# A change to a kernel

A Trainium2 kernel in Tile. Each change is traced through the code before it is run; then its result is given, and at the end why.

## The inputs

From the reference program:

~~~python
D_MODEL = 1024
BATCH = 1
SEQ = 512
DEPTH = 1
MEM_LEN = 256
MOBA_HEADS = 8
MOBA_HEAD_DIM = 64
MOBA_BLOCK = 256
MOBA_TOPK = 3
FOX_HEADS = 8
FOX_HEAD_DIM = 64
MEM_HEADS = 4
MEM_HEAD_DIM = 128
Q_BLOCK = 128
ROPE_THETA = 500000.0
ROPE_FRACTION_DIV = 4
N_BRANCHES = 3
D_FF = ((-((-8 * D_MODEL) // 3)) + 255) // 256 * 256
NORM_EPS = 1e-6
MOBA_WIDTH = MOBA_HEADS * MOBA_HEAD_DIM
FOX_WIDTH = FOX_HEADS * FOX_HEAD_DIM
MEM_WIDTH = MEM_HEADS * MEM_HEAD_DIM
IN_SIZES = (MOBA_WIDTH,) * 3 + (FOX_WIDTH,) * 3 + (FOX_HEADS, MEM_WIDTH) + (D_MODEL,) * N_BRANCHES
D_IN = sum(IN_SIZES)
kernel_name = "hybrid_moba_fox_memory_layer"
_drawn_inputs = setup_inputs
def setup_inputs(seed: int = 0) -> dict:
    key = jax.random.key(seed)
    ks = jax.random.split(key, 24)
    L = DEPTH
    def normal(k, shape, scale):
        return jax.random.normal(k, shape, jnp.float32) * scale
    def gain(k, shape):
        return 1.0 + 0.1 * jax.random.normal(k, shape, jnp.float32)
    return {
        "x": normal(ks[0], (BATCH, SEQ, D_MODEL), 1.0),
        "mem": normal(ks[1], (BATCH, MEM_LEN, D_MODEL), 1.0),
        "g_mix": gain(ks[2], (L, D_MODEL)),
        "w_in": normal(ks[3], (L, D_MODEL, D_IN), D_MODEL ** -0.5),
        "b_forget": 4.0 + 0.5 * jax.random.normal(ks[4], (L, FOX_HEADS), jnp.float32),
        "g_q_moba": gain(ks[5], (L, MOBA_HEAD_DIM)),
        "g_k_moba": gain(ks[6], (L, MOBA_HEAD_DIM)),
        "g_q_fox": gain(ks[7], (L, FOX_HEAD_DIM)),
        "g_k_fox": gain(ks[8], (L, FOX_HEAD_DIM)),
        "g_q_mem": gain(ks[9], (L, MEM_HEAD_DIM)),
        "g_k_mem": gain(ks[10], (L, MEM_HEAD_DIM)),
        "g_mem": gain(ks[11], (L, D_MODEL)),
        "w_mem_kv": normal(ks[12], (L, D_MODEL, 2 * MEM_WIDTH), D_MODEL ** -0.5),
        "w_br_moba": normal(ks[13], (L, MOBA_WIDTH, D_MODEL), MOBA_WIDTH ** -0.5),
        "w_br_fox": normal(ks[14], (L, FOX_WIDTH, D_MODEL), FOX_WIDTH ** -0.5),
        "w_br_mem": normal(ks[15], (L, MEM_WIDTH, D_MODEL), MEM_WIDTH ** -0.5),
        "w_out": normal(ks[16], (L, D_MODEL, D_MODEL), D_MODEL ** -0.5),
        "g_ffn": gain(ks[17], (L, D_MODEL)),
        "w_gate": normal(ks[18], (L, D_MODEL, D_FF), D_MODEL ** -0.5),
        "w_up": normal(ks[19], (L, D_MODEL, D_FF), D_MODEL ** -0.5),
        "w_down": normal(ks[20], (L, D_FF, D_MODEL), D_FF ** -0.5),
    }
def setup_inputs(seed=0):
    import zlib
    import numpy as np
    out = dict(_drawn_inputs(seed))
    spreads = {}
    factors = {'g_q_moba': 5.983,
     'g_k_moba': 5.891,
     'g_q_fox': 4.584,
     'g_k_fox': 4.977,
     'g_q_mem': 8.0,
     'g_k_mem': 8.0,
     'g_mem': 6.234}
    for name, (base, spread) in spreads.items():
        noise = np.random.default_rng([zlib.crc32(name.encode()), seed]).standard_normal(out[name].shape)
        drawn = base * np.exp(spread * noise) if base else spread * noise
        out[name] = jnp.asarray(drawn.astype(out[name].dtype))
    for name, factor in factors.items():
        out[name] = (out[name] * factor).astype(out[name].dtype)
    return out
~~~

## The kernel

This version passes the check below.

~~~python
from collections import deque
from contextlib import ExitStack
import numpy as np
import concourse.bass as bass
import concourse.tile as tile
from concourse import mybir
from concourse._compat import with_exitstack
from concourse.masks import make_identity
F32 = mybir.dt.float32
F32R = mybir.dt.float32r
AF = mybir.ActivationFunctionType
OP = mybir.AluOpType
AX = mybir.AxisListType
P = 128
S = 512
NT = S // P
M = 256
MT = M // P
D = 1024
KD = D // P
DFF = 2816
KF = DFF // P
EPS = 1e-6
BIG = 1e30
SLOT = 1056
NSLOT = 47
Q_M, K_M, V_M, Q_F, K_F, V_F, Q_C, A_M, A_F, A_C = (
    0, 512, 1024, 1536, 2048, 2560, 3080, 3592, 4616, 5640)
PASSES = ((0, 0), (0, 1), (1, 0))
def f32(ap):
    return ap.bitcast(F32)
@with_exitstack
def hybrid_layer(ctx, tc, rope, x, mem, g_mix, w_in, b_forget, g_q_moba, g_k_moba, g_q_fox,
                 g_k_fox, g_q_mem, g_k_mem, g_mem, w_mem_kv, w_br_moba, w_br_fox, w_br_mem,
                 w_out, g_ffn, w_gate, w_up, w_down, out):
    nc = tc.nc
    act, dve, pool, pe = nc.scalar, nc.vector, nc.gpsimd, nc.tensor
    consts = ctx.enter_context(tc.tile_pool(name="consts", bufs=1))
    U = ctx.enter_context(tc.tile_pool(name="u", bufs=1))
    small = ctx.enter_context(tc.tile_pool(name="small", bufs=6))
    psum = ctx.enter_context(tc.tile_pool(name="psum", bufs=1, space=bass.MemoryType.PSUM))
    dram = ctx.enter_context(tc.tile_pool(name="dram", bufs=1, space=bass.MemoryType.DRAM))
    ctx.enter_context(tc.manual_schedule())
    def slot(name, dt=F32):
        return U.tile([P, SLOT], dt, name=name, tag="u", bufs=NSLOT)
    table = [None]
    def use_table(name):
        if table[0] != name:
            act.preload_act_table_set(name)
            table[0] = name
    halves = {}
    def half_slot(name):
        t = halves.pop(name, None)
        if t is not None:
            return t[:, 512:1024]
        halves[name] = t = slot(name)
        return t[:, :512]
    BANKS = {"m": 3, "a": 5}
    def bank(tag):
        return psum.tile([P, 512], F32, name="ps_" + tag, tag=tag, bufs=BANKS[tag])
    def sm(name, w, bufs=6):
        return small.tile([P, w], F32, name=name, tag=name, bufs=bufs)
    def dsrc(t, offset, pattern):
        return bass.AP(tensor=t.tensor, offset=t.offset + offset, ap=pattern)
    pieces = []
    def plan_cols(w, rows, ncols, col, width):
        for k in range(0, rows // P, 4):
            pieces.append((dsrc(w, k * P * ncols + col, [[ncols, P], [P * ncols, 4], [1, width]]),
                           4, width))
    DIN = w_in.shape[2]
    for c in (0, 256):
        plan_cols(w_mem_kv, D, 1024, c, 256)
    for c in (512, 768):
        plan_cols(w_mem_kv, D, 1024, c, 256)
    for c in (0, 256):
        plan_cols(w_in, D, DIN, Q_C + c, 256)
    def plan_gates(a, wb, chunks):
        for c in chunks:
            plan_cols(w_in, D, DIN, a + 256 * c, 256)
            plan_cols(wb, 512, D, 256 * c, 256)
    for b in (Q_M, K_M, V_M):
        plan_cols(w_in, D, DIN, b, 256)
    plan_gates(A_C, w_br_mem, (0, 1))
    for b in (Q_M, K_M, V_M):
        plan_cols(w_in, D, DIN, b + 256, 256)
    plan_gates(A_C, w_br_mem, (2, 3))
    plan_cols(w_in, D, DIN, V_F + 256, 264)
    plan_cols(w_in, D, DIN, Q_F + 256, 256)
    plan_cols(w_in, D, DIN, K_F + 256, 256)
    plan_gates(A_M, w_br_moba, (0, 1))
    for b in (Q_F, K_F, V_F):
        plan_cols(w_in, D, DIN, b, 256)
    plan_gates(A_M, w_br_moba, (2, 3))
    plan_gates(A_F, w_br_fox, (0, 1, 2, 3))
    for c in range(0, D, 256):
        plan_cols(w_out, D, D, c, 256)
    for c in range(0, DFF, 256):
        plan_cols(w_gate, D, DFF, c, 256)
        plan_cols(w_up, D, DFF, c, 256)
    for k in range(KF):
        pieces.append((dsrc(w_down, k * P * D, [[D, P], [1, D]]), 1, D))
    raws, split = {}, {}
    st = {"load": 0, "split": 0, "take": 0}
    RAW_AHEAD = 3
    def load_next():
        i = st["load"]
        if i >= len(pieces):
            return
        src, nk, w = pieces[i]
        r = slot("w_raw")
        dst = r[:, :nk * w] if nk == 1 else r[:, :nk * w].rearrange("p (k c) -> p k c", k=nk)
        nc.sync.dma_start(dst, src)
        raws[i] = r
        st["load"] += 1
    def split_next():
        i = st["split"]
        if i >= len(pieces):
            return
        _, nk, w = pieces[i]
        n = nk * w
        if i not in split:
            split[i] = slot("w_hi", F32R), slot("w_lo", F32R)
            c = slice(0, n // 2)
        else:
            c = slice(n // 2, n)
        r, (hi, lo) = raws[i], split[i]
        act.activation(hi[:, c], r[:, c], AF.Copy)
        pend.append(lambda: dve.tensor_tensor(lo[:, c], r[:, c], f32(hi[:, c]), op=OP.subtract))
        if c.start:
            run_pend()
            raws.pop(i)
            split[i] = tuple(t[:, :n].rearrange("p (k c) -> p k c", k=nk) for t in (hi, lo))
            st["split"] += 1
            load_next()
    def take(n):
        while st["split"] < st["take"] + n:
            split_next()
        run_pend()
        got = [split.pop(st["take"] + j) for j in range(n)]
        st["take"] += n
        return got
    side = deque()
    deferred = []
    pace = {"credit": 0.0, "ns": 0, "n": 0}
    QUANTUM = 1300
    AHEAD = 2
    pend = []
    def run_pend():
        for fn in pend:
            fn()
        pend.clear()
    def run_due():
        due = [d for d in deferred if d[0] <= 1]
        deferred[:] = [[d[0] - 1, d[1]] for d in deferred if d[0] > 1]
        for d in due:
            d[1]()
    def tick():
        if st["split"] < st["take"] + AHEAD:
            split_next()
        run_due()
        if side:
            pace["credit"] += side[0][0]
            while pace["credit"] >= 1 and side:
                pace["credit"] -= 1
                side.popleft()[1]()
        if not side:
            pace["credit"] = 0.0
        run_pend()
    def mm(ps, lhsT, rhs, n, start, stop):
        if pace["ns"] >= QUANTUM:
            pace["ns"] = 0
            tick()
        pe.matmul(ps, lhsT, rhs, start=start, stop=stop)
        pace["ns"] += n * 0.42
    def flush_side():
        while side:
            side.popleft()[1]()
            run_due()
            run_pend()
        for _ in range(2):
            run_due()
            run_pend()
    def beside(steps, rate):
        side.extend((rate, fn) for fn in steps)
    def later(n, fn):
        deferred.append([n, fn])
    def evac_split(hi, lo, src, scale=None, late=False):
        if scale is None:
            act.activation(hi, src, AF.Copy)
            def low():
                dve.tensor_tensor(lo, src, f32(hi), op=OP.subtract)
        else:
            act.activation(hi, src, AF.Copy, scale=scale)
            def low():
                dve.scalar_tensor_tensor(lo, src, scale, f32(hi), op0=OP.mult, op1=OP.subtract)
        if late:
            pend.append(low)
        else:
            low()
    def rsqrt(ss, inv_n, w, delay=0):
        v, y0, a, r = sm("rv", 16), sm("ry", 16), sm("ra", 16), sm("rr", 16)
        v, y0, a, r = v[:, :w], y0[:, :w], a[:, :w], r[:, :w]
        def estimate():
            dve.tensor_scalar(v, ss, inv_n, EPS, op0=OP.mult, op1=OP.add)
            use_table("natural_log_exp_and_others")
            act.activation(a, v, AF.Ln)
            act.activation(y0, a, AF.Exp, scale=-0.5)
        def newton():
            dve.tensor_tensor(a, y0, y0, op=OP.mult)
            dve.scalar_tensor_tensor(a, a, -0.5, v, op0=OP.mult, op1=OP.mult)
            dve.scalar_tensor_tensor(r, a, 1.5, y0, op0=OP.add, op1=OP.mult)
        if delay:
            later(delay, estimate)
            later(delay + 1, newton)
        else:
            estimate()
            newton()
        return r
    use_table("natural_log_exp_and_others")
    grow_mem = consts.tile([8, P], F32, name="grow_mem")
    nc.scalar.dma_start(grow_mem, g_mem.rearrange("o (k p) -> (o k) p", p=P))
    mem_h, x_t = [], []
    def load_mem(half):
        r = slot("mem_h")
        v = r[:, :1024].rearrange("p (t d) -> p t d", t=MT)
        nc.sync.dma_start(v, mem[0, :, half * 512:(half + 1) * 512].rearrange("(t p) d -> p t d", p=P))
        mem_h.append(v)
    def load_x():
        r = slot("x_t")
        t = len(x_t)
        nc.sync.dma_start(r[:, :D], x[0, t * P:(t + 1) * P, :])
        x_t.append(r)
    load_mem(0)
    load_next()
    load_mem(1)
    for _ in range(3):
        load_next()
    load_x()
    ident = consts.tile([P, P], F32, name="ident")
    make_identity(nc, ident)
    NG = 22
    GMIX, GFFN, GQF, GQM, GQC, GKF, GKM, GKC = 0, 8, 16, 17, 18, 19, 20, 21
    grow = consts.tile([NG, P], F32, name="grow")
    nc.sync.dma_start(grow[0:8], g_mix.rearrange("o (k p) -> (o k) p", p=P))
    nc.sync.dma_start(grow[8:16], g_ffn.rearrange("o (k p) -> (o k) p", p=P))
    for r, g in ((GQF, g_q_fox), (GQM, g_q_moba), (GKF, g_k_fox), (GKM, g_k_moba)):
        nc.sync.dma_start(grow[r:r + 1].rearrange("o (a d) -> o a d", a=2),
                            dsrc(g, 0, [[64, 1], [0, 2], [1, 64]]))
    nc.sync.dma_start(grow[GQC:GQC + 1], g_q_mem)
    nc.sync.dma_start(grow[GKC:GKC + 1], g_k_mem)
    load_x()
    rope_t = consts.tile([P, NT, 32], F32, name="rope_t")
    nc.gpsimd.dma_start(rope_t, rope)
    grot = consts.tile([P, 2, 16], F32, name="grot")
    nc.gpsimd.dma_start(grot[:, 0], dsrc(g_q_moba, 0, [[0, P], [1, 16]]))
    nc.gpsimd.dma_start(grot[:, 1], dsrc(g_k_moba, 0, [[0, P], [1, 16]]))
    bfor = consts.tile([P, 8], F32, name="bfor")
    nc.gpsimd.dma_start(bfor, dsrc(b_forget, 0, [[0, P], [1, 8]]))
    mz = consts.tile([P, 512], F32, name="mz")
    pool.memset(mz, 0.0)
    pool.affine_select(mz[:, 384:512], mz[:, 384:512], pattern=[[-1, P]], compare_op=OP.is_ge,
                       fill=BIG, base=0, channel_multiplier=1)
    gcol_mem = consts.tile([P, 8], F32, name="gcol_mem")
    gcol = consts.tile([P, NG], F32, name="gcol")
    cg = consts.tile([P, 2, NT, 16], F32, name="cg")
    sg = consts.tile([P, 2, NT, 16], F32, name="sg")
    tp = bank("a")
    pe.transpose(tp[:, :8], grow_mem, ident[:8, :8])
    dve.tensor_copy(gcol_mem, tp[:, :8])
    mhT = []
    def turn_mem(half):
        banks = [bank("a"), bank("a")]
        mslots = [slot("mhT", F32R) for _ in range(2)]
        for b in range(2):
            for kk in range(2):
                for t in range(MT):
                    k = 2 * b + kk
                    pe.transpose(banks[b][:, kk * 256 + t * P:kk * 256 + (t + 1) * P],
                                 mem_h[half][:, t, k * P:(k + 1) * P], ident)
        for kk in range(2):
            for b in range(2):
                k = 4 * half + 2 * b + kk
                hi, lo = (mslots[b][:, kk * 512 + o:kk * 512 + o + 256] for o in (0, 256))
                evac_split(hi, lo, banks[b][:, kk * 256:(kk + 1) * 256], gcol_mem[:, k:k + 1])
        for b in range(2):
            for kk in range(2):
                mhT.append(tuple(mslots[b][:, kk * 512 + o:kk * 512 + o + 256] for o in (0, 256)))
    def mem_rms():
        ssp, ssm = sm("ssp", 4, 1), sm("ssm", 2, 1)
        for t in range(MT):
            for half in range(2):
                sq = half_slot("sqm")
                act.activation(sq, mem_h[half][:, t, :], AF.Square,
                               accum_out=ssp[:, 2 * t + half:2 * t + half + 1])
        dve.tensor_reduce(ssm, ssp.rearrange("p (t a) -> p t a", a=2), axis=AX.X, op=OP.add)
        return rsqrt(ssm, 1.0 / D, 2)
    def small_gains():
        tg = bank("a")
        pe.transpose(tg[:, :NG], grow, ident[:NG, :NG])
        dve.tensor_copy(gcol, tg[:, :NG])
        for a in (0, 64):
            dve.memset(gcol[a:a + 16, GQM:GQM + 1], 1.0)
            dve.memset(gcol[a:a + 16, GKM:GKM + 1], 1.0)
        dve.tensor_scalar(gcol[:, GQF:GQM + 1], gcol[:, GQF:GQM + 1], -(64.0 ** -0.5), None, op0=OP.mult)
        dve.tensor_scalar(gcol[:, GQC:GQC + 1], gcol[:, GQC:GQC + 1], -(128.0 ** -0.5), None, op0=OP.mult)
        for j in range(2):
            g = grot[:, j:j + 1, :].to_broadcast([P, NT, 16])
            pool.tensor_tensor(cg[:, j], rope_t[:, :, 0:16], g, op=OP.mult)
            for a in (0, 8):
                g8 = grot[:, j:j + 1, 8 - a:16 - a].to_broadcast([P, NT, 8])
                pool.tensor_tensor(sg[:, j, :, a:a + 8], rope_t[:, :, 16 + a:24 + a], g8, op=OP.mult)
    def tok_group(lhs, t, W, n, tag="m"):
        ps = bank(tag)
        nk = len(lhs)
        for k in range(nk):
            for a, b in PASSES:
                mm(ps[:, :n], lhs[k][a][:, t * P:(t + 1) * P], W[k // 4][b][:, k % 4, :n], n,
                   (k == 0 and (a, b) == PASSES[0]), (k == nk - 1 and (a, b) == PASSES[-1]))
        return ps
    def mem_groups(first=False):
        ps = [bank("m"), bank("m")]
        for half in range(2):
            W = take(1)[0]
            for t in range(MT):
                for k in range(4 * half, 4 * half + 4):
                    for a, b in PASSES:
                        mm(ps[t][:, :256], mhT[k][a][:, t * P:(t + 1) * P], W[b][:, k % 4, :], 256,
                           (k == 0 and (a, b) == PASSES[0]), (k == KD - 1 and (a, b) == PASSES[-1]))
                if first and half == 0 and t == 0:
                    turn_mem(1)
        return ps
    def head_chunk(lhs, ntok, d, kind, gc, dst, blk0, scale=None, lag=8, pre=None):
        if lhs is not None:
            W = take(2)
        nh = 256 // d
        raw = slot("raw")
        ss = sm("ss", 16, 4)
        for t in range(ntok):
            ps = tok_group(lhs, t, W, 256) if lhs is not None else pre[t]
            r = raw[:, t * 256:(t + 1) * 256]
            if scale is None:
                act.activation(r, ps[:, :256], AF.Copy)
            else:
                act.activation(r, ps[:, :256], AF.Copy, scale=scale[:, t:t + 1])
            sq = small.tile([P, 256], F32, name="sq", tag="sq", bufs=2)
            act.activation(sq, r, AF.Square)
            pend.append(lambda t=t, sq=sq: dve.tensor_reduce(
                ss[:, t * nh:(t + 1) * nh], sq.rearrange("p (h d) -> p h d", h=nh),
                axis=AX.X, op=OP.add))
            if t == ntok - 1:
                w = ntok * nh
                rs = rsqrt(ss[:, :w], 1.0 / d, w, 2)
                def norm(t0, t1):
                    n = (t1 - t0) * nh
                    r3 = raw[:, t0 * 256:t1 * 256].rearrange("p (g d) -> p g d", d=d)
                    pool.tensor_tensor(r3, r3, rs[:, t0 * nh:t1 * nh, None].to_broadcast([P, n, d]),
                                       op=OP.mult)
                def rotate():
                    j = 0 if gc == GQM else 1
                    r4 = raw[:, :ntok * 256].rearrange("p (t h d) -> p t h d", t=ntok, h=nh)
                    tmp = small.tile([P, ntok, nh, 16], F32, name="rtmp", tag="rtmp", bufs=2)
                    for a in (0, 8):
                        pool.tensor_tensor(
                            tmp[:, :, :, a:a + 8], r4[:, :, :, 8 - a:16 - a],
                            sg[:, j, :, None, a:a + 8].to_broadcast([P, ntok, nh, 8]), op=OP.mult)
                    pool.tensor_tensor(r4[:, :, :, :16], r4[:, :, :, :16],
                                       cg[:, j, :, None, :].to_broadcast([P, ntok, nh, 16]), op=OP.mult)
                    pool.tensor_tensor(r4[:, :, :, :16], r4[:, :, :, :16], tmp, op=OP.add)
                later(4, lambda: norm(0, 2))
                if ntok == NT:
                    later(5, lambda: norm(2, 4))
                if kind == "rope":
                    later(6, rotate)
                def turn_pair(blk):
                    tb = bank("a")
                    for tt in range(ntok):
                        pe.transpose(tb[:, tt * P:(tt + 1) * P],
                                     raw[:, tt * 256 + blk * P:tt * 256 + (blk + 1) * P], ident)
                    g = gcol[:, gc:gc + 1]
                    if gc in (GQM, GQF):
                        o = slot("qT", F32R)
                        dst[blk0 + blk] = o
                        o2 = [(o[:, 0:512], o[:, 0:512]), (o[:, 512:1024], o[:, 512:1024])]
                    else:
                        ks = [slot("kT", F32R), slot("kT", F32R)]
                        dst[blk0 + blk] = ks
                        o2 = [(k[:, 0:512], k[:, 512:1024]) for k in ks]
                    for h, (hi, lo) in enumerate(o2):
                        r = slice(64 * h, 64 * h + 64)
                        act.activation(hi[r], tb[r], AF.Copy, scale=g[r])
                    for h, (hi, lo) in enumerate(o2):
                        r = slice(64 * h, 64 * h + 64)
                        q = slice(64 - 64 * h, 128 - 64 * h)
                        dve.scalar_tensor_tensor(lo[q if gc in (GQM, GQF) else r], tb[r], g[r],
                                                 f32(hi[r]), op0=OP.mult, op1=OP.subtract)
                    if gc not in (GQM, GQF):
                        def double():
                            nc.gpsimd.dma_start(ks[0][64:128, :1024], ks[0][0:64, :1024])
                            nc.gpsimd.dma_start(ks[1][0:64, :1024], ks[1][64:128, :1024])
                        later(1, double)
                def turn(blk):
                    if d == 64:
                        return turn_pair(blk)
                    tb = bank("a")
                    w = ntok * P
                    for tt in range(ntok):
                        pe.transpose(tb[:, tt * P:(tt + 1) * P],
                                     raw[:, tt * 256 + blk * P:tt * 256 + (blk + 1) * P], ident)
                    o = slot("qkT", F32R)
                    evac_split(o[:, :w], o[:, w:2 * w], tb[:, :w], gcol[:, gc:gc + 1])
                    dst[blk0 + blk] = (o[:, :w], o[:, w:2 * w])
                later(lag, lambda: turn(0))
                later(lag + 1, lambda: turn(1))
    QC, KC, VC = {}, {}, {}
    QM, KM, VM = {}, {}, {}
    QF, KF_, VF = {}, {}, {}
    hT = []
    def prep_x(t):
        ssx = sm("ssx", 1, 4)
        junk = slot("junk")
        act.activation(junk[:, :D], x_t[t][:, :D], AF.Square, accum_out=ssx)
        r = rsqrt(ssx, 1.0 / D, 1)
        pool.tensor_scalar(x_t[t][:, :D], x_t[t][:, :D], r, 1.0, op0=OP.mult, op1=OP.mult)
    def turn_x(k):
        tb = bank("a")
        for t in range(NT):
            pe.transpose(tb[:, t * P:(t + 1) * P], x_t[t][:, k * P:(k + 1) * P], ident)
        o = slot("hT", F32R)
        evac_split(o[:, :512], o[:, 512:1024], tb, gcol[:, GMIX + k:GMIX + k + 1])
        hT.append((o[:, :512], o[:, 512:1024]))
    def idle():
        pass
    beside([idle] * 4 + [lambda: prep_x(0), lambda: prep_x(1), small_gains, idle, idle,
                         lambda: prep_x(2), lambda: prep_x(3), idle]
           + [lambda k=k: turn_x(k) for k in range(KD)], 1.0)
    turn_mem(0)
    for c in range(2):
        pre = mem_groups(c == 0)
        if c == 0:
            load_x()
            load_x()
            rs_mem = mem_rms()
        head_chunk(None, MT, 128, "plain", GKC, KC, 2 * c, scale=rs_mem, lag=6, pre=pre)
    vslots = [slot("memv", F32R) for _ in range(MT)]
    for c in range(2):
        pre = mem_groups()
        for t in range(MT):
            ps = pre[t]
            hi, lo = (vslots[t][:, o + c * 256:o + (c + 1) * 256] for o in (0, 512))
            evac_split(hi, lo, ps[:, :256], rs_mem[:, t:t + 1])
    flush_side()
    for c in range(2):
        head_chunk(hT, NT, 128, "plain", GQC, QC, 2 * c)
    YC, YM, YF = {}, {}, {}
    def mem_attention():
        state = {}
        def scores(h, u):
            ps = bank("a")
            for i2 in range(2):
                i = 2 * u + i2
                for a, b in PASSES:
                    pe.matmul(ps[:, i2 * 256:(i2 + 1) * 256], QC[h][a][:, i * P:(i + 1) * P],
                              KC[h][b], start=(a, b) == PASSES[0], stop=(a, b) == PASSES[-1])
            state["s", h, u] = ps
        def softmax(h, u):
            ps = state.pop(("s", h, u))
            pt = half_slot("p_t")
            mn, sume, rc = sm("mn", 2), sm("se", 2), sm("rc", 2)
            dve.tensor_reduce(mn, ps.rearrange("p (a b) -> p a b", a=2), axis=AX.X, op=OP.min)
            state["p", h, u] = pt, ps, mn, sume, rc
        def exps(h, u):
            pt, ps, mn, sume, rc = state["p", h, u]
            for i2 in range(2):
                act.activation(pt[:, i2 * 256:(i2 + 1) * 256], ps[:, i2 * 256:(i2 + 1) * 256], AF.Exp,
                               scale=-1.0, bias=mn[:, i2:i2 + 1], accum_out=sume[:, i2:i2 + 1])
            def scale():
                dve.reciprocal(rc, sume)
                for i2 in range(2):
                    c = slice(i2 * 256, (i2 + 1) * 256)
                    pool.tensor_scalar(pt[:, c], pt[:, c], rc[:, i2:i2 + 1], 1.0, op0=OP.mult,
                                       op1=OP.mult)
            later(1, scale)
        def turn(h, u):
            if u == 0:
                state["t", h] = slot("memph", F32R), slot("mempl", F32R)
            pt = state.pop(("p", h, u))[0]
            tb = bank("a")
            for j in range(2):
                for i2 in range(2):
                    pe.transpose(tb[:, j * 256 + i2 * P:j * 256 + (i2 + 1) * P],
                                 pt[:, i2 * 256 + j * P:i2 * 256 + (j + 1) * P], ident)
            hi, lo = (t[:, :1024].rearrange("p (j q) -> p j q", j=2)[:, :, u * 256:(u + 1) * 256]
                      for t in state["t", h])
            evac_split(hi, lo, tb.rearrange("p (j q) -> p j q", j=2), late=True)
        def values(h):
            PT = state.pop(("t", h))
            yb = bank("a")
            for j in range(2):
                for a, b in PASSES:
                    pe.matmul(yb, vslots[j][:, a * 512 + h * P:a * 512 + (h + 1) * P],
                              PT[b][:, j * 512:(j + 1) * 512],
                              start=(j == 0 and (a, b) == PASSES[0]),
                              stop=(j == 1 and (a, b) == PASSES[-1]))
            o = slot("yT", F32R)
            evac_split(o[:, :512], o[:, 512:1024], yb, late=True)
            YC[h] = (o[:, :512], o[:, 512:1024])
        units = [(h, u) for h in range(4) for u in range(2)]
        steps = []
        for n in range(len(units) + 4):
            def step(n=n):
                if n < len(units):
                    scores(*units[n])
                    softmax(*units[n])
                if 0 <= n - 4 < len(units) and units[n - 4][1] == 1:
                    values(units[n - 4][0])
                if 0 <= n - 2 < len(units):
                    turn(*units[n - 2])
                if n < len(units):
                    exps(*units[n])
            steps.append(step)
        return steps
    def attention(pairs, Q, K, V, Y, bias):
        state = {}
        def scores(p, s, i):
            nk = (i + 1) * P
            n = max(256, nk)
            ps = bank("a")
            for b in range(2):
                pe.matmul(ps[:, :n], Q[p][:, s * 512 + i * P:s * 512 + (i + 1) * P],
                          K[p][s][:, b * 512:b * 512 + n], start=b == 0, stop=b == 1)
            state["s", p, s, i] = ps
        def softmax(p, s, i):
            nk = (i + 1) * P
            ps = state.pop(("s", p, s, i))
            pt = half_slot("p_t")
            mn, sume, rc = sm("mn", 2), sm("se", 2), sm("rc", 2)
            mn, sume, rc = mn[:, :1], sume[:, :1], rc[:, :1]
            if bias is None:
                dve.tensor_tensor_reduce(pt[:, :nk], ps[:, :nk], mz[:, 384 - i * P:512], op0=OP.add,
                                         op1=OP.min, scale=1.0, scalar=3e38, accum_out=mn)
            else:
                cb = bias[2 * p + s]
                first = 3e38
                if i:
                    m0 = sm("m0", 1)
                    dve.tensor_tensor_reduce(pt[:, :i * P], ps[:, :i * P], cb[:, :i * P], op0=OP.add,
                                             op1=OP.min, scale=1.0, scalar=3e38, accum_out=m0)
                    first = m0
                dve.tensor_tensor_reduce(pt[:, i * P:nk], ps[:, i * P:nk],
                                         cb[:, 512 + i * P:512 + nk], op0=OP.add, op1=OP.min,
                                         scale=1.0, scalar=first, accum_out=mn)
            state["p", p, s, i] = pt, mn, sume, rc
        def exps(p, s, i):
            nk = (i + 1) * P
            pt, mn, sume, rc = state["p", p, s, i]
            act.activation(pt[:, :nk], pt[:, :nk], AF.Exp, scale=-1.0, bias=mn, accum_out=sume)
            def scale():
                dve.reciprocal(rc, sume)
                pool.tensor_scalar(pt[:, :nk], pt[:, :nk], rc, 1.0, op0=OP.mult, op1=OP.mult)
            later(1, scale)
        def turn(p, s, i):
            half = i // 2
            if i % 2 == 0:
                if half == 0:
                    t = slot("pt0", F32R)[:, :1024].rearrange("p (a j q) -> p a j q", a=2, j=2)
                    state["t", p, s, half] = t[:, 0], t[:, 1]
                else:
                    state["t", p, s, half] = tuple(
                        slot("pt1", F32R)[:, :1024].rearrange("p (j q) -> p j q", j=4)
                        for _ in range(2))
                for t in state["t", p, s, half]:
                    pool.memset(f32(t[:, i + 1, 0:P]), 0.0)
            pt = state.pop(("p", p, s, i))[0]
            tb = bank("a")
            for j in range(i + 1):
                pe.transpose(tb[:, j * P:(j + 1) * P], pt[:, j * P:(j + 1) * P], ident)
            o = (i % 2) * P
            hi, lo = (t[:, :i + 1, o:o + P] for t in state["t", p, s, half])
            evac_split(hi, lo, tb[:, :(i + 1) * P].rearrange("p (j q) -> p j q", q=P), late=True)
        def values(p, s, half):
            PT = state.pop(("t", p, s, half))
            nj = 2 * half + 2
            yb = bank("a")
            for j in range(nj):
                for b in range(2):
                    pe.matmul(yb[:, :256], V[p][:, j, 2 * s:2 * s + 2, :], PT[b][:, j, :],
                              start=(j == 0 and b == 0), stop=(j == nj - 1 and b == 1))
            if (s, half) == (0, 0):
                state["y", p] = half_slot("y32")
            y32 = state["y", p]
            own, oth = slice(64 * s, 64 * s + 64), slice(64 - 64 * s, 128 - 64 * s)
            c = slice(half * 256, half * 256 + 256)
            act.activation(y32[own, c], yb[oth, :256], AF.Copy)
            pend.append(lambda: dve.tensor_tensor(y32[own, c], yb[own, :256], y32[own, c], op=OP.add))
            if (s, half) == (1, 1):
                def finish():
                    o = slot("yT", F32R)
                    evac_split(o[:, :512], o[:, 512:1024], y32, late=True)
                    Y[p] = (o[:, :512], o[:, 512:1024])
                later(1, finish)
                state.pop(("y", p))
        units = [(p, s, 2 * half + e) for p in pairs for half in range(2) for s in range(2)
                 for e in range(2)]
        LAG = 4
        steps = []
        for n in range(len(units) + LAG + 2):
            def step(n=n):
                if n < len(units):
                    scores(*units[n])
                    softmax(*units[n])
                m = n - LAG - 2
                if 0 <= m < len(units) and units[m][2] % 2 == 1:
                    p, s, i = units[m]
                    values(p, s, i // 2)
                m += 2
                if 0 <= m < len(units):
                    turn(*units[m])
                if n < len(units):
                    exps(*units[n])
            steps.append(step)
        return steps
    def v_chunk(V, pairs, n=256, extra=None):
        W = take(2)
        for p in pairs:
            V[p] = slot("v", F32R)[:, :1024].rearrange("p (j s d) -> p j s d", j=4, s=4)
        for t in range(NT):
            ps = tok_group(hT, t, W, n)
            for a, p in enumerate(pairs):
                src = ps[:, a * P:(a + 1) * P].rearrange("p (s d) -> p s d", s=2)
                evac_split(V[p][:, t, 0:4:3, :], V[p][:, t, 1:3, :], src, late=True)
            if extra is not None:
                extra(t, ps)
    acc, mg = {}, {}
    def feat_group(W, f, rhs, ps, c0=0, n=512):
        nk = len(rhs)
        for k in range(nk):
            for a, b in PASSES:
                mm(ps[:, c0:c0 + n], W[k // 4][a][:, k % 4, f * P:(f + 1) * P],
                   rhs[k][b][:, c0:c0 + n], n,
                   (k == 0 and (a, b) == PASSES[0]), (k == nk - 1 and (a, b) == PASSES[-1]))
    def gate_chunk(bi, Y, jc):
        if bi == 0:
            acc[jc] = slot("acc")
        W = take(2)
        th = slot("th")
        for f in range(2):
            ps = bank("m")
            feat_group(W, f, hT, ps)
            use_table("exp_and_others")
            act.activation(th[:, f * 512:(f + 1) * 512], ps, AF.Tanh, scale=0.5)
        W = take(1)
        if any(p not in Y for p in range(4)):
            flush_side()
        rhs = [Y[p] for p in range(4)]
        for f in range(2):
            ps = bank("m")
            feat_group(W, f, rhs, ps)
            t = th[:, f * 512:(f + 1) * 512]
            a = acc[jc][:, f * 512:(f + 1) * 512]
            if bi == 0:
                dve.scalar_tensor_tensor(a, t, 1.0, ps, op0=OP.add, op1=OP.mult)
                continue
            dve.scalar_tensor_tensor(t, t, 1.0, ps, op0=OP.add, op1=OP.mult)
            if bi == 1:
                pool.tensor_tensor(a, a, t, op=OP.add)
                continue
            dve.tensor_tensor(a, a, t, op=OP.add)
            o = slot("mg", F32R)
            hi, lo = o[:, :512], o[:, 512:1024]
            act.activation(hi, a, AF.Copy, scale=0.5)
            dve.scalar_tensor_tensor(lo, a, 0.5, f32(hi), op0=OP.mult, op1=OP.subtract)
            mg[2 * jc + f] = (hi, lo)
    head_chunk(hT, NT, 64, "rope", GQM, QM, 0)
    beside(mem_attention(), 0.75)
    head_chunk(hT, NT, 64, "rope", GKM, KM, 0)
    v_chunk(VM, (0, 1))
    later(2, lambda: beside(attention((0, 1), QM, KM, VM, YM, None), 0.5))
    for jc in (0, 1):
        gate_chunk(0, YC, jc)
    head_chunk(hT, NT, 64, "rope", GQM, QM, 2)
    head_chunk(hT, NT, 64, "rope", GKM, KM, 2)
    v_chunk(VM, (2, 3))
    later(2, lambda: beside(attention((2, 3), QM, KM, VM, YM, None), 0.5))
    for jc in (2, 3):
        gate_chunk(0, YC, jc)
    z = consts.tile([P, NT, 8], F32, name="z")
    bias = {}
    def forget(t, ps):
        dve.tensor_tensor(z[:, t, :], ps[:, 256:264], bfor, op=OP.add)
        if t == NT - 1:
            w = NT * 8
            zf = z.rearrange("p t h -> p (t h)")
            a, e, s, q, r = (small.tile([P, w], F32, name="lf" + str(j), tag="lf" + str(j), bufs=1)
                             for j in range(5))
            def f1():
                act.activation(a, zf, AF.Abs)
                act.activation(e, a, AF.Exp, scale=-1.0)
            def f2():
                dve.tensor_scalar(a, e, 2.0, None, op0=OP.add)
                dve.reciprocal(s, a)
                dve.tensor_tensor(s, s, e, op=OP.mult)
                dve.tensor_tensor(q, s, s, op=OP.mult)
                dve.tensor_scalar(r, q, 1.0 / 17, 1.0 / 15, op0=OP.mult, op1=OP.add)
            def f3(ns):
                for n in ns:
                    dve.tensor_tensor(r, r, q, op=OP.mult)
                    dve.tensor_scalar(r, r, 1.0 / n, None, op0=OP.add)
            def f4():
                dve.scalar_tensor_tensor(r, r, 2.0, s, op0=OP.mult, op1=OP.mult)
                dve.scalar_tensor_tensor(r, zf, 0.0, r, op0=OP.min, op1=OP.subtract)
            def cum():
                tb = bank("a")
                for tt in range(NT):
                    pe.transpose(tb[:8, tt * P:(tt + 1) * P], r[:, tt * 8:(tt + 1) * 8], ident)
                c = slot("cum")
                dve.memset(c[:8, 512:1024], 0.0)
                dve.tensor_tensor_scan(c[:8, 0:512], tb[:8, :], c[:8, 512:1024], initial=0.0,
                                       op0=OP.add, op1=OP.add)
                cd = dram.tile([8, 512], F32, name="cum_d")
                nc.scalar.dma_start(cd, c[:8, 0:512])
                state_c.append(cd)
            later(1, f1)
            later(2, f2)
            for j, n in enumerate((13, 11, 9, 7, 5, 3, 1)):
                later(3 + j, lambda n=n: f3((n,)))
            later(10, f4)
            later(12, cum)
    state_c = []
    def load_bias(h):
        b = bias[h] = slot("ckb")
        nc.scalar.dma_start(b[:, :512], state_c[0][h:h + 1, :].to_broadcast([P, 512]))
    def mask_bias(h):
        b = bias[h]
        pool.tensor_tensor(b[:, 512:1024].rearrange("p (a k) -> p a k", a=4),
                           b[:, :512].rearrange("p (a k) -> p a k", a=4),
                           mz[:, None, 384:512].to_broadcast([P, 4, P]), op=OP.add)
    v_chunk(VF, (2, 3), 264, forget)
    head_chunk(hT, NT, 64, "plain", GQF, QF, 2)
    head_chunk(hT, NT, 64, "plain", GKF, KF_, 2)
    for h in (4, 5, 6, 7):
        load_bias(h)
    for h in (4, 5, 6, 7):
        later(h, lambda h=h: mask_bias(h))
    later(10, lambda: beside(attention((2, 3), QF, KF_, VF, YF, bias), 0.65))
    for jc in (0, 1):
        gate_chunk(1, YM, jc)
    head_chunk(hT, NT, 64, "plain", GQF, QF, 0)
    head_chunk(hT, NT, 64, "plain", GKF, KF_, 0)
    for h in (0, 1, 2, 3):
        load_bias(h)
    v_chunk(VF, (0, 1))
    for h in (0, 1, 2, 3):
        later(h + 1, lambda h=h: mask_bias(h))
    later(2, lambda: beside(attention((0, 1), QF, KF_, VF, YF, bias), 0.85))
    for jc in (2, 3):
        gate_chunk(1, YM, jc)
    for jc in range(4):
        gate_chunk(2, YF, jc)
    use_table("natural_log_exp_and_others")
    mgl = [mg[j] for j in range(KD)]
    x1 = []
    for t in range(NT):
        r = slot("x1")
        nc.sync.dma_start(r[:, :D], x[0, t * P:(t + 1) * P, :])
        x1.append(r)
    ss2 = consts.tile([P, NT, 4], F32, name="ss2")
    def out_group(t, c, W):
        ps = tok_group(mgl, t, W, 256)
        xs = x1[t][:, c * 256:(c + 1) * 256]
        dve.tensor_tensor(xs, ps[:, :256], xs, op=OP.add)
        sq = small.tile([P, 256], F32, name="sq", tag="sq", bufs=2)
        act.activation(sq, xs, AF.Square, accum_out=ss2[:, t, c:c + 1])
    for c in range(2):
        W = take(2)
        for t in range(NT):
            out_group(t, c, W)
    W2, W3 = take(2), take(2)
    h2 = {}
    h2T = []
    def norm2(t):
        s1 = sm("s1", 1, 4)
        dve.tensor_reduce(s1, ss2[:, t, :], axis=AX.X, op=OP.add)
        r = rsqrt(s1, 1.0 / D, 1)
        h2[t] = slot("h2")
        dve.tensor_scalar(h2[t][:, :D], x1[t][:, :D], r, None, op0=OP.mult)
    def turn2(u):
        for b4, tag in enumerate("aaaa"):
            tb = bank(tag)
            for k2 in range(2):
                k = 2 * b4 + k2
                for t2 in range(2):
                    o = k2 * 256 + t2 * P
                    pe.transpose(tb[:, o:o + P], h2[2 * u + t2][:, k * P:(k + 1) * P], ident)
            for k2 in range(2):
                k = 2 * b4 + k2
                if u == 0:
                    o = slot("h2T", F32R)
                    h2T.append((o[:, :512], o[:, 512:1024]))
                hi, lo = (a[:, u * 256:(u + 1) * 256] for a in h2T[k])
                evac_split(hi, lo, tb[:, k2 * 256:(k2 + 1) * 256], gcol[:, GFFN + k:GFFN + k + 1])
    for t in range(NT):
        out_group(t, 2, W2)
        out_group(t, 3, W3)
        norm2(t)
        if t == 2:
            turn2(0)
    use_table("silu_and_others")
    gT = []
    def glu(sl, ps_g):
        act.activation(sl, ps_g, AF.Silu)
    def glu_end(sl, ps_u):
        dve.tensor_tensor(sl, sl, ps_u, op=OP.mult)
        o = slot("gT", F32R)
        evac_split(o[:, :512], o[:, 512:1024], sl)
        gT.append((o[:, :512], o[:, 512:1024]))
    Wg, Wu = take(2), take(2)
    ps4 = [bank("m"), bank("m"), bank("m"), bank("a")]
    for half in range(2):
        for n, (W, f) in enumerate(((Wg, 0), (Wg, 1), (Wu, 0), (Wu, 1))):
            feat_group(W, f, h2T, ps4[n], half * 256, 256)
            if half == 0 and n == 1:
                turn2(1)
    sl = slot("silu")
    for f in range(2):
        glu(sl[:, f * 512:(f + 1) * 512], ps4[f])
    for f in range(2):
        glu_end(sl[:, f * 512:(f + 1) * 512], ps4[2 + f])
    for c in range(1, DFF // 256):
        Wg = take(2)
        sl = slot("silu")
        for f in range(2):
            ps = bank("m")
            feat_group(Wg, f, h2T, ps)
            glu(sl[:, f * 512:(f + 1) * 512], ps)
        Wu = take(2)
        for f in range(2):
            ps = bank("m")
            feat_group(Wu, f, h2T, ps)
            glu_end(sl[:, f * 512:(f + 1) * 512], ps)
    accs = [bank(tag) for tag in "aaaaammm"]
    TAIL = 6
    def down(t, n, k, W):
        ps = accs[2 * t + n]
        for a, b in PASSES:
            mm(ps, gT[k][a][:, t * P:(t + 1) * P], W[b][:, 0, n * 512:(n + 1) * 512], 512,
               (k == 0 and (a, b) == PASSES[0]), (k == KF - 1 and (a, b) == PASSES[-1]))
    for k in range(KF - TAIL):
        W = take(1)[0]
        for t in range(NT):
            for n in range(2):
                down(t, n, k, W)
    Ws = take(TAIL)
    for t in range(NT):
        for n in range(2):
            for j in range(TAIL):
                down(t, n, KF - TAIL + j, Ws[j])
            o = slot("o")
            dve.tensor_tensor(o[:, :512], accs[2 * t + n], x1[t][:, n * 512:(n + 1) * 512], op=OP.add)
            nc.sync.dma_start(out[0, t * P:(t + 1) * P, n * 512:(n + 1) * 512], o[:, :512])
def rope_table():
    half, rot = 8, 16
    inv = (np.float32(1.0) / (np.float32(500000.0) ** (
        np.arange(half, dtype=np.float32) * np.float32(2.0) / np.float32(rot)))).astype(np.float32)
    ang = np.arange(S, dtype=np.float32)[:, None] * inv[None, :]
    cos, sin = np.cos(ang), np.sin(ang)
    t = np.concatenate([cos, cos, -sin, sin], axis=1).astype(np.float32)
    return np.ascontiguousarray(t.reshape(NT, P, 32).transpose(1, 0, 2))
_INS = ['x', 'mem', 'g_mix', 'w_in', 'b_forget', 'g_q_moba', 'g_k_moba', 'g_q_fox', 'g_k_fox',
        'g_q_mem', 'g_k_mem', 'g_mem', 'w_mem_kv', 'w_br_moba', 'w_br_fox', 'w_br_mem', 'w_out',
        'g_ffn', 'w_gate', 'w_up', 'w_down']
_OUTS = [((1, 512, 1024), 'float32')]
def kernel(**inputs):
    import concourse.bacc as _bacc
    from concourse.bass_utils import run_bass_kernel_spmd as _run
    nc = _bacc.Bacc("TRN2", target_bir_lowering=False, num_devices=1)
    arrays, args = {}, []
    rope = rope_table()
    arrays["const_rope"] = rope
    args.append(nc.dram_tensor("const_rope", rope.shape, F32, kind="ExternalInput").ap())
    for name in _INS:
        a = np.ascontiguousarray(inputs[name])
        arrays[f"in_{name}_dram"] = a
        args.append(nc.dram_tensor(f"in_{name}_dram", a.shape, mybir.dt.from_np(a.dtype),
                                   kind="ExternalInput").ap())
    for i, (shape, dtype) in enumerate(_OUTS):
        dt = mybir.dt.from_np(np.dtype(dtype))
        args.append(nc.dram_tensor(f"out_{i}_dram", shape, dt, kind="ExternalOutput").ap())
    with tile.TileContext(nc) as tc:
        hybrid_layer(tc, *args)
    r = _run(nc, [arrays], core_ids=[0])
    return r.results[0]["out_0_dram"]
~~~

## The check

Each version is built for the chip and then run in the instruction-level simulator with its race detector on. The run must end, and the outputs must be finite and agree with the reference within bounds. A version can fail by a data race, a semaphore race, a deadlock, NaN or inf, wrong values, a read of memory that it has not written, or a refusal by the build. The simulator fills memory that was never written with NaN and refuses most reads of bytes that still belong to an earlier tile. Tile gives a tile its slot at its first write; tiles of one tag take their slots in the order in which the code first writes them, while other ready work may be reordered; a deadlock over slots is found when the kernel is built.

## Change 1, to the kernel above

~~~diff
--- before.py
+++ after.py
@@ -197,10 +197,16 @@
             pend.append(low)
         else:
             low()
-    def rsqrt(ss, inv_n, w, delay=0):
+    def rsqrt(ss, inv_n, w, delay=0, rows=None, nh=1):
         v, y0, a, r = sm("rv", 16), sm("ry", 16), sm("ra", 16), sm("rr", 16)
         v, y0, a, r = v[:, :w], y0[:, :w], a[:, :w], r[:, :w]
+        def by_rows(o, i):
+            o3, i3 = (q.rearrange("p (t h) -> p t h", h=nh) for q in (o, i))
+            dve.tensor_tensor(o3, i3, rows[:, :, None].to_broadcast([P, w // nh, nh]), op=OP.mult)
         def estimate():
+            if rows is not None:
+                by_rows(ss, ss)
+                by_rows(ss, ss)
             dve.tensor_scalar(v, ss, inv_n, EPS, op0=OP.mult, op1=OP.add)
             use_table("natural_log_exp_and_others")
             act.activation(a, v, AF.Ln)
@@ -209,6 +215,8 @@
             dve.tensor_tensor(a, y0, y0, op=OP.mult)
             dve.scalar_tensor_tensor(a, a, -0.5, v, op0=OP.mult, op1=OP.mult)
             dve.scalar_tensor_tensor(r, a, 1.5, y0, op0=OP.add, op1=OP.mult)
+            if rows is not None:
+                by_rows(r, r)
         if delay:
             later(delay, estimate)
             later(delay + 1, newton)
@@ -285,15 +293,10 @@
         for b in range(2):
             for kk in range(2):
                 mhT.append(tuple(mslots[b][:, kk * 512 + o:kk * 512 + o + 256] for o in (0, 256)))
-    def mem_rms():
-        ssp, ssm = sm("ssp", 4, 1), sm("ssm", 2, 1)
-        for t in range(MT):
-            for half in range(2):
-                sq = half_slot("sqm")
-                act.activation(sq, mem_h[half][:, t, :], AF.Square,
-                               accum_out=ssp[:, 2 * t + half:2 * t + half + 1])
-        dve.tensor_reduce(ssm, ssp.rearrange("p (t a) -> p t a", a=2), axis=AX.X, op=OP.add)
-        return rsqrt(ssm, 1.0 / D, 2)
+    ssp, ssm = sm("ssp", 4, 1), sm("ssm", 2, 1)
+    def mem_square(t, half):
+        act.activation(half_slot("sqm"), mem_h[half][:, t, :], AF.Square,
+                       accum_out=ssp[:, 2 * t + half:2 * t + half + 1])
     def small_gains():
         tg = bank("a")
         pe.transpose(tg[:, :NG], grow, ident[:NG, :NG])
@@ -317,7 +320,7 @@
                 mm(ps[:, :n], lhs[k][a][:, t * P:(t + 1) * P], W[k // 4][b][:, k % 4, :n], n,
                    (k == 0 and (a, b) == PASSES[0]), (k == nk - 1 and (a, b) == PASSES[-1]))
         return ps
-    def mem_groups(first=False):
+    def mem_groups():
         ps = [bank("m"), bank("m")]
         for half in range(2):
             W = take(1)[0]
@@ -326,10 +329,8 @@
                     for a, b in PASSES:
                         mm(ps[t][:, :256], mhT[k][a][:, t * P:(t + 1) * P], W[b][:, k % 4, :], 256,
                            (k == 0 and (a, b) == PASSES[0]), (k == KD - 1 and (a, b) == PASSES[-1]))
-                if first and half == 0 and t == 0:
-                    turn_mem(1)
         return ps
-    def head_chunk(lhs, ntok, d, kind, gc, dst, blk0, scale=None, lag=8, pre=None):
+    def head_chunk(lhs, ntok, d, kind, gc, dst, blk0, lag=8, pre=None, rows=None):
         if lhs is not None:
             W = take(2)
         nh = 256 // d
@@ -338,10 +339,7 @@
         for t in range(ntok):
             ps = tok_group(lhs, t, W, 256) if lhs is not None else pre[t]
             r = raw[:, t * 256:(t + 1) * 256]
-            if scale is None:
-                act.activation(r, ps[:, :256], AF.Copy)
-            else:
-                act.activation(r, ps[:, :256], AF.Copy, scale=scale[:, t:t + 1])
+            act.activation(r, ps[:, :256], AF.Copy)
             sq = small.tile([P, 256], F32, name="sq", tag="sq", bufs=2)
             act.activation(sq, r, AF.Square)
             pend.append(lambda t=t, sq=sq: dve.tensor_reduce(
@@ -349,7 +347,7 @@
                 axis=AX.X, op=OP.add))
             if t == ntok - 1:
                 w = ntok * nh
-                rs = rsqrt(ss[:, :w], 1.0 / d, w, 2)
+                rs = rsqrt(ss[:, :w], 1.0 / d, w, 2, rows=rows, nh=nh)
                 def norm(t0, t1):
                     n = (t1 - t0) * nh
                     r3 = raw[:, t0 * 256:t1 * 256].rearrange("p (g d) -> p g d", d=d)
@@ -415,12 +413,17 @@
     QM, KM, VM = {}, {}, {}
     QF, KF_, VF = {}, {}, {}
     hT = []
-    def prep_x(t):
-        ssx = sm("ssx", 1, 4)
-        junk = slot("junk")
-        act.activation(junk[:, :D], x_t[t][:, :D], AF.Square, accum_out=ssx)
-        r = rsqrt(ssx, 1.0 / D, 1)
+    ssx = sm("ssx", NT, 1)
+    def square_x(t):
+        act.activation(slot("junk")[:, :D], x_t[t][:, :D], AF.Square, accum_out=ssx[:, t:t + 1])
+    def scale_x(t):
+        r = rsx[t // 2][:, t % 2:t % 2 + 1]
         pool.tensor_scalar(x_t[t][:, :D], x_t[t][:, :D], r, 1.0, op0=OP.mult, op1=OP.mult)
+    rsx = {}
+    def rms_x(half):
+        rsx[half] = rsqrt(ssx[:, 2 * half:2 * half + 2], 1.0 / D, 2, 1)
+        later(3, lambda: scale_x(2 * half))
+        later(3, lambda: scale_x(2 * half + 1))
     def turn_x(k):
         tb = bank("a")
         for t in range(NT):
@@ -430,17 +433,26 @@
         hT.append((o[:, :512], o[:, 512:1024]))
     def idle():
         pass
-    beside([idle] * 4 + [lambda: prep_x(0), lambda: prep_x(1), small_gains, idle, idle,
-                         lambda: prep_x(2), lambda: prep_x(3), idle]
+    rs_mem = sm("rsm", MT, 1)
+    def rms_mem():
+        dve.tensor_reduce(ssm, ssp.rearrange("p (t a) -> p t a", a=2), axis=AX.X, op=OP.add)
+        r = rsqrt(ssm, 1.0 / D, 2)
+        dve.tensor_copy(rs_mem, r)
+    beside([lambda: mem_square(0, 0), lambda: mem_square(1, 0), lambda: mem_square(0, 1),
+            lambda: mem_square(1, 1), rms_mem, lambda: square_x(0), lambda: square_x(1),
+            lambda: rms_x(0), small_gains, lambda: square_x(2), lambda: square_x(3),
+            lambda: rms_x(1), idle, idle, idle]
            + [lambda k=k: turn_x(k) for k in range(KD)], 1.0)
+    split_next()
+    split_next()
     turn_mem(0)
+    turn_mem(1)
     for c in range(2):
-        pre = mem_groups(c == 0)
+        pre = mem_groups()
         if c == 0:
             load_x()
             load_x()
-            rs_mem = mem_rms()
-        head_chunk(None, MT, 128, "plain", GKC, KC, 2 * c, scale=rs_mem, lag=6, pre=pre)
+        head_chunk(None, MT, 128, "plain", GKC, KC, 2 * c, lag=8, pre=pre, rows=rs_mem)
     vslots = [slot("memv", F32R) for _ in range(MT)]
     for c in range(2):
         pre = mem_groups()
~~~

### Trace

1. The diff, hunk by hunk.
 - `rsqrt` gains `rows` and `nh`. `by_rows` multiplies a `[P, w]` statistic by `rows`, twice in `estimate` and once in `newton`.
 - `mem_rms` goes. `ssp` and `ssm` are made earlier, and `mem_square(t, half)` makes one square each, in `half_slot("sqm")`.
 - `mem_groups` loses `first` and its inner `turn_mem(1)`.
 - `head_chunk` loses `scale` and gains `rows`. The PSUM evacuation is now a plain Copy, and `rows`/`nh` go to `rsqrt`.
 - `prep_x` is split into `square_x`, `rms_x` and `scale_x`, with one `ssx` tile `[P, 4]` and a dict `rsx`.
 - `rs_mem` becomes a tile `sm("rsm", MT, 1)`, written by `rms_mem` in the side queue. The side list is reordered.
 - Two `split_next()` calls and `turn_mem(1)` come before the memory chunks. `lag` goes from 6 to 8 and `rows=rs_mem` is passed.

2. Algebra of `rows`. Is scaling after the statistic the same as scaling before it? With unscaled `raw`, the row sum of squares is S. `by_rows(ss, ss)` twice gives S·rho², which is the sum for scaled rows. `newton` gives rsqrt(S·rho²/d + EPS), times rho, and `norm` applies that to unscaled `raw`. The product is the old value. For K, `w = 4`, `nh = 2`, so `o3` is `[P, 2, 2]` and `rows[:, :, None].to_broadcast([P, 2, 2])` matches it in shape. The operands are SBUF on VectorE, with identical in-place patterns. Numerically this closes, provided `rows` holds its value.

3. Prologue splitting. `load_next` has placed pieces 0 to 3. The first `split_next` takes `slice(0, 512)` of piece 0 and queues its subtraction. The second takes 512 to 1024, runs `run_pend`, pops `raws[0]` and calls `load_next` for piece 4. `st["split"]` becomes 1, and `take(1)` later accepts that piece. Both halves are complete before `split[0]` is rearranged, so this closes.

4. `turn_mem(1)` up front. It takes two "a" banks of five after one for `tp` and two for `turn_mem(0)`. Each is written and then evacuated in order, `mhT` receives k = 0..3 and then 4..7, and `mem_h[1]` is loaded by then. Nothing is missing here.

5. Tick arithmetic. `mm` adds `n * 0.42`, which is 107.52 for n = 256. After 12 calls `pace["ns"]` is 1290.24, below 1300, and after 13 it is 1397.76. A tick therefore precedes global mm 14, 27, 40, 53, 66, 79 and 92. One `mem_groups` call makes 2 halves × 2 t × 4 k × 3 passes = 48 mm. The transposes use `pe.transpose` and add nothing. So chunk c = 0 holds ticks 1, 2 and 3, and c = 1 starts at mm 49, with tick 4 at mm 53.

6. Side queue at rate 1.0. Each tick adds 1 credit and pops one step. Tick 1 runs `mem_square(0, 0)`, tick 2 `mem_square(1, 0)`, tick 3 `mem_square(0, 1)`, tick 4 `mem_square(1, 1)` and tick 5 `rms_mem`. No `flush_side` happens before then, and `take` runs only `run_pend`.

7. Who writes `rs_mem` before `estimate` reads it? After tick 3, `head_chunk(None, ..., rows=rs_mem)` for c = 0 calls `rsqrt(..., 2, rows=rows, nh=nh)`, which does `later(2, estimate)` and `later(3, newton)`. At tick 4 `run_due` finds `d[0]` = 2, not due, and makes it 1. At tick 5 `run_due` finds 1 and calls `estimate`. In `tick`, `run_due()` stands before `side.popleft()[1]()`. So at tick 5 `by_rows(ss, ss)` is issued first, and only then does `rms_mem` issue `dve.tensor_copy(rs_mem, r)`.

8. Could another line have written `rs_mem` earlier? Its tile line only names it: `rs_mem = sm("rsm", MT, 1)`. The only writer is the copy in `rms_mem`, and the tag `rsm` has no other tile. Could dependency tracking turn the order around? The read comes first in the code, so the later copy is a write after that read, not its producer. The two `by_rows` multiplications therefore take bytes of a tile that has no write. The read occurs on every schedule, since these counts are fixed in Python.

9. The rest of the c = 0 chain. `newton` runs at tick 6, after the tick 5 copy, so its own `by_rows(r, r)` reads a written `rs_mem`. Only the two multiplications in `estimate` are early. Chunk c = 1 registers its `rsqrt` after tick 7, so its estimate at tick 9 comes after the write. The fault is confined to the first K chunk.

10. Does `turn(0)` with `lag=8` read `gcol` in time? It was registered after tick 3 and is due at tick 11. `small_gains` is the ninth side step, at tick 9. That read is after its write.

11. The x path. `square_x(0)` and `square_x(1)` run at ticks 6 and 7, and `rms_x(0)` at tick 8, with estimate at 9, newton at 10 and both `scale_x` at 11. `load_x` for t = 2 and 3 is issued after c = 0, before ticks 10 and 11. `rms_x(1)` at tick 12 puts scaling at tick 15, and `turn_x(0)` is the sixteenth step. `rsx` is set when `rms_x` runs. The `rr` ring of 6 sees about five allocations around this stretch, and tracked accesses order any reuse. This path closes.

12. Value uses of `rs_mem`. `evac_split(..., rs_mem[:, t:t + 1])` comes after the c = 1 chunk, beyond tick 5, and reads written bytes.

13. Weighing. Everything but step 7 closes. The early read is certain, and it comes before any output. NaN in K would follow if the read were let through, but the read of an unwritten tile is met first. A builder that refuses a tile without a write is a lesser alternative. The forecast is a read of memory that was never written.

Verdict before the run: it reads memory that it has not written, or goes out of bounds (chance of passing: 4 in 100).

### Result

The version read memory that it had not written, or went out of bounds.

~~~text
RuntimeError: Attempt to read data for sbuf tensor rsm_126 (id: 28) accessed memory that's uninitialized
~~~

## Trying a fix

Step 7 of the trace found this fault: `rsm_126` in the message is `rs_mem`, read by `by_rows(ss, ss)` from `run_due()` at tick 5 before `rms_mem` is popped. The repair must move the `tensor_copy` to tick 4, with all four squares still ahead of the reduction.

~~~diff
--- before.py
+++ after.py
@@ -436,9 +436,10 @@
     rs_mem = sm("rsm", MT, 1)
     def rms_mem():
+        mem_square(1, 1)
         dve.tensor_reduce(ssm, ssp.rearrange("p (t a) -> p t a", a=2), axis=AX.X, op=OP.add)
         r = rsqrt(ssm, 1.0 / D, 2)
         dve.tensor_copy(rs_mem, r)
     beside([lambda: mem_square(0, 0), lambda: mem_square(1, 0), lambda: mem_square(0, 1),
-            lambda: mem_square(1, 1), rms_mem, lambda: square_x(0), lambda: square_x(1),
+            rms_mem, idle, lambda: square_x(0), lambda: square_x(1),
             lambda: rms_x(0), small_gains, lambda: square_x(2), lambda: square_x(3),
             lambda: rms_x(1), idle, idle, idle]
~~~

`rms_mem` becomes the fourth side step and makes the last square itself, so `rs_mem` is written at tick 4, before the first `estimate` at tick 5. The `idle` keeps every later step at its tick, so `small_gains`, the x scaling and `turn_x` keep the order that steps 10 and 11 checked. The `sqm` halves still pair up. What remains is a fault the early stop hid, such as a ring deadlock; the counted rings stay below six live tiles. Chance of passing: 86 in 100.

The patched version passed the check.

The run confirms that `rs_mem` is written before its first reader; no chip ran the patched version. The patch cures the fault. Tick 4 now carries a square and the whole of `rms_mem`. "must move the `tensor_copy` to tick 4" is too strong: calling the patched `rms_mem()` between the first `mem_groups()` and the first `head_chunk`, with an `idle` in its place in the list, also serves. "the first `estimate` at tick 5" is the first deferred one; `rms_mem` runs its own at tick 4.

## Why change 1 failed

The rule is how Tile tracks accesses: a read is bound only to writes issued before it, and a writer that comes later in the code is made to follow the read instead.

The first kernel was protected because it called `mem_rms()`, whose `rsqrt` had no delay, before `head_chunk`.

A chip would be harmed: the first K chunk's statistic would be multiplied by whatever bytes lay there. Not run.

The trace in hindsight. Steps 5 to 7 decided it, and step 8 closed off any other writer. Recounted, `newton` at tick 6, the second chunk's estimate at tick 9, `turn(0)` at tick 11 and `small_gains` at tick 9 hold, and they hold in the patched version too. One label in step 11 is false: the 192 calls of the four `mem_groups` give only 14 ticks, so the scaling it puts at tick 15 runs in the first round of `flush_side`, after the fifteenth side step and still before `turn_x(0)`. In step 6, "`take` runs only `run_pend`" leaves out `split_next`, which pops nothing from `side` or `deferred`. The result settles the choice left in step 13 between a builder refusal and a simulated read: the simulator met the read. The passing run bears out the outcome of steps 2, 3, 4 and 11; of their lines the patch rewrites only one in the side list, where `square_x(0)` and `square_x(1)` keep their ticks.

To carry over. When a value once computed inline moves into a paced callback queue, count the tick at which its writer and each deferred reader run, and within one tick check which queue is drained first. When a reader is delayed, recheck the consumers of its result too; when a writer is moved forward, recheck that its own inputs are complete and that the later steps keep their ticks.
